# A change to a kernel

A Trainium2 kernel in raw Bass. Each change is traced through the code before it is run; then its result is given, and at the end why.

## The inputs

From the reference program:

~~~python
D_MODEL = 1024
BATCH = 1
SEQ = 512
DEPTH = 2
GRID_W = 64
CTX_LEN = 256
EPS = 1e-6
N_HEADS = 8
N_KV_HEADS = 2
GQA_GROUP = N_HEADS // N_KV_HEADS
HEAD_DIM = 64
AXIS_DIM = HEAD_DIM // 2
ATT_W = N_HEADS * HEAD_DIM
KV_W = N_KV_HEADS * HEAD_DIM
ATT_SCALE = HEAD_DIM ** -0.5
ROPE_THETA = 10000.0
Q_BLOCK = 128
SC_W = 512
CONV_K = 3
HY_W = 512
HY_ORDER = 2
HY_BANDS = 16
HY_EMB = 1 + 2 * HY_BANDS
HY_FH = 64
HY_FAST_DECAY = 0.3
HY_SLOW_DECAY = 1.5
HY_DECAY_TARGET = 1e-2
PEER_HEADS = 8
PEER_NKEYS = 128
PEER_N = PEER_NKEYS * PEER_NKEYS
PEER_DK = 128
PEER_TOPK = 16
PEER_CHUNK = 128
Q0 = 0
K0 = Q0 + ATT_W
V0 = K0 + KV_W
SC0 = V0 + KV_W
HY0 = SC0 + 3 * SC_W
GT0 = HY0 + (HY_ORDER + 1) * HY_W
IN_W = GT0 + 3 * D_MODEL
kernel_name = 'hybrid_attn_conv_hyena_peer_dit'
~~~

The reference program's inputs, by name, type and shape:

~~~text
x: float32 [1, 512, 1024]
c: float32 [1, 1024]
ctx: float32 [1, 256, 1024]
c_ctx: float32 [1024]
w_mod: float32 [2, 1024, 6144]
b_mod: float32 [2, 6144]
g_norm1: float32 [2, 1024]
g_norm2: float32 [2, 1024]
w_in: float32 [2, 1024, 6912]
q_gain: float32 [2, 64]
k_gain: float32 [2, 64]
sc_conv_w: float32 [2, 3, 512]
hy_conv_w: float32 [2, 3, 1536]
hy_conv_b: float32 [2, 1536]
hy_w1: float32 [2, 33, 64]
hy_b1: float32 [2, 64]
hy_f1: float32 [2, 64]
hy_w2: float32 [2, 64, 64]
hy_b2: float32 [2, 64]
hy_f2: float32 [2, 64]
hy_w3: float32 [2, 64, 2048]
hy_decay: float32 [2, 2, 512]
hy_bias: float32 [2, 2, 512]
w_br_att: float32 [2, 512, 1024]
w_br_sc: float32 [2, 512, 1024]
w_br_hy: float32 [2, 512, 1024]
w_out: float32 [2, 1024, 1024]
peer_wq: float32 [2, 1024, 1024]
peer_subkeys: float32 [2, 8, 2, 128, 64]
peer_u: float32 [2, 16384, 1024]
peer_v: float32 [2, 16384, 1024]
g_final: float32 [1024]
~~~

## The kernel

This version passes the check below. Parts that the changes do not touch are left out, as marked.

~~~python
# ... lines 1 to 3 stand in the diff
import concourse.bass as bass
from concourse import mybir
F32 = mybir.dt.float32
F32R = mybir.dt.float32r
U32 = mybir.dt.uint32
I32 = mybir.dt.int32
ALU = mybir.AluOpType
ACT = mybir.ActivationFunctionType
AX = mybir.AxisListType
P = 128
D = 1024
DEPTH = 2
L_LAT, L_CTX = 512, 256
T_ALL = L_LAT + L_CTX
KD = D // P
NT_LAT, NT_CTX = L_LAT // P, L_CTX // P
NT = NT_LAT + NT_CTX
# ... lines 21 to 24 left out
W_BR = 512
KB_BR = W_BR // P
# ... lines 27 to 52 left out
def dft_tables(length):
# ... lines 54 to 59 left out
    parts = [cos, sin, cos.T, sin.T, np.cos(ang), -np.sin(ang)]
# ... lines 61 to 75 left out
    for a, length in ((0, L_LAT), (4, L_CTX)):
# ... lines 77 to 83 left out
class Steps:
    def __init__(self, eng, sem):
        self.eng, self.sem, self.n = eng, sem, 0
# ... lines 87 to 90 left out
    def wait(self, n=None):
        self.eng.wait_ge(self.sem, self.n if n is None else n)
class Phase:
    count = 0
    def __init__(self, nc, gathers=False):
        self.nc, self.sems, self.gathers = nc, [], gathers
        Phase.count += 1
        self.tag = f"p{Phase.count}"
    def sem(self, name):
        s = self.nc.alloc_semaphore(f"{name}_{self.tag}")
        self.sems.append(s)
        return s
    def __enter__(self):
        self.stack = ExitStack()
        self.block = self.stack.enter_context(self.nc.Block(no_gpsimd_drain=self.gathers))
# ... lines 106 to 111 left out
class Chip:
    def __init__(self, nc, ctx, io):
        self.nc, self.io = nc, io
        self.arena_at, self.views = (nc.sbuf_base + 31) // 32 * 32, {}
        self.arena = ctx.enter_context(nc.sbuf_tensor("arena", [P, 204 * 256], F32))
# ... lines 117 to 129 left out
        self.xs = self.at(0, NT, D)
        self.hT = self.own(24, KD, T_ALL)
        self.hT_low = self.rounded(24, KD, T_ALL)
        self.hT_high = self.rounded(176, KD, T_ALL)
    def at(self, kib, *shape):
        n = int(np.prod(shape))
        v = self.arena[:, int(kib * 256):int(kib * 256) + n]
        return self._shaped(v, shape)
# ... lines 138 to 146 left out
    def warm_up(self, ph, pe, times, bank=7):
        warmed = ph.sem("warmed")
        for _ in range(times):
            last = self.nc.tensor.matmul(self.psum[:, bank * 512:bank * 512 + P], self.ident[:], self.ones[:],
                                         start=True, stop=True)
        last.then_inc(warmed, 1)
        pe.wait_ge(warmed, 1)
# ... lines 154 to 160 left out
    def bank(self, b, width=512, parts=P):
        return self.psum[0:parts, b * 512:b * 512 + width]
def phase_load(c):
    nc, io = c.nc, c.io
# ... lines 165 to 168 left out
        def _(sp):
            sp.dma_start(c.cond[:], io["cond"]).then_inc(cond_in, 16)
        @ph.block.gpsimd
        def _(pool):
            nc.gpsimd.memset(c.ident[:], 0.0).then_inc(made, 1)
            pool.wait_ge(made, 1)
            nc.gpsimd.affine_select(out=c.ident[:], in_=c.ident[:], compare_op=ALU.not_equal, fill=1.0,
                                    base=0, pattern=[[-1, P]], channel_multiplier=1).then_inc(made, 1)
        @ph.block.vector
        def _(dve):
            nc.vector.memset(c.ones[:], 1.0).then_inc(made_ones, 1)
        @ph.block.scalar
        def _(act):
            act.wait_ge(cond_in, 16)
            nc.scalar.activation(c.cond[:], c.cond[:], ACT.Silu).then_inc(cond_done, 1)
# ... lines 184 to 187 left out
class SplitRing:
    def __init__(self, c, ph, blocks, at=48, slots=4, ahead=0, high_at=None):
# ... lines 190 to 212 left out
    def split(self, eng, engine=None, blocks=None, done=None):
        nc = self.c.nc
        for n in range(self.ahead, len(self.blocks)) if blocks is None else blocks:
            s, kt = n % self.slots, self.blocks[n][1]
            eng.wait_ge(self.high_ready, n - self.ahead + 1)
            split(nc, engine or nc.gpsimd, self.high[:, s, 0:kt], self.low[:, s, 0:kt],
                  self.raw[:, s, 0:kt]).then_inc(self.ready if done is None else done, 1)
# ... lines 220 to 226 left out
    def parts(self, n):
        return self.high[:, n % self.slots], self.low[:, n % self.slots]
class Mixing:
    def __init__(self, c, apart):
        self.c, self.apart = c, apart
        if apart:
# ... lines 233 to 239 stand in the diff
            self.hidden, self.mlp_at = c.at(124, T), (197, 199, 193, 201, 203, 203.25)
            self.hTc, self.hTc_low, self.hTc_high = (
                c.own(24, KD, L_CTX), c.rounded(24, KD, L_CTX), c.rounded(32, KD, L_CTX))
            self.qT, self.kT, self.vK = c.at(116, PAIRS, T), c.at(124, KV_HEADS, T_ALL), c.at(96, NT, P)
            self.qkv_at = (168, 173, 178, 183, 185, 190, 192.5, 192.75)
# ... lines 245 to 251 stand in the diff
            self.hT, self.hT_low, self.hT_high = c.hT, c.hT_low, c.hT_high
            self.vN, self.x1N, self.x2T = c.at(116, NT, W_BR), c.at(128, NT, W_BR), c.at(140, KB_BR, T)
            self.ysc, self.yhy = c.own(92, KB_BR, T), c.own(104, KB_BR, T)
            self.cgs, self.cx, self.yc = c.at(152, 2, T), c.at(158, 2, T), c.at(164, 2, T)
            self.uu, self.mirror = c.at(170, 2, T), c.at(104, 2, T // 2)
            self.hidden, self.mlp_at = c.at(107, T), (160, 163, 166, 172, 176, 176.25)
# ... lines 258 to 264 stand in the diff
        self.y_low = [c.rounded(at, KB_BR, T) for at in ys_at]
        self.y_high = [c.rounded(at, KB_BR, T) for at in y_high_at]
        self.yT = self.ys[0]
    def h_of(self, t):
        if self.apart and t >= NT_LAT:
# ... lines 270 to 278 stand in the diff
            return self.spectrum(nt, order)[0:2]
        return self.c.at(170, nt, W_BR), self.c.at(178, nt, W_BR)
class Experts:
    SUM_LAG, FETCH = 2, 3
# ... lines 283 to 290 left out
        self.n_all = len(tiles) * self.per_tile
# ... lines 292 to 309 left out
        self.parts = iter(())
    def sem(self, name):
        s = self.c.nc.alloc_semaphore(f"expert_{name}_{Phase.count}")
        self.sems.append(s)
        return s
# ... lines 315 to 322 left out
        for _ in self.topk(dve, 0):
# ... lines 324 to 397 left out
    def wait(self, dve, apart=False):
# ... lines 399 to 509 left out
    def __init__(self, experts=None, first=0, last=0, steps=1):
        self.experts, self.first, self.n, self.steps = experts, first, last - first, steps
    def place(self, s, part=0, parts=1):
        return self.first + self.n * (s * parts + part + 1) // (self.steps * parts)
    def tensor(self, pe, s, part=0, parts=1):
        if self.experts:
            self.experts.sum_up(pe, self.place(s, part, parts))
    def vector(self, dve, s):
        if self.experts:
            self.experts.dot(dve, self.place(s))
    def scalar(self, act, s):
        if self.experts:
            self.experts.weigh(act, self.place(s))
    def gpsimd(self, pool, s):
        if self.experts:
            self.experts.gather(pool, self.place(s))
class FilterMlp:
    def __init__(self, c, ph, layer, width, at):
        self.c, self.layer, self.width = c, layer, width
# ... lines 529 to 535 left out
        io, layer = self.c.io, self.layer
# ... lines 537 to 552 left out
    def vector(self, dve, i):
        c, b = self.c, C_FIL + 2 * i
        dve.wait_ge(self.summed, i + 1)
        at = (2 + (0 if self.width == L_LAT else 2 * i)) * 512
        c.nc.vector.tensor_scalar(self.a[0:FH, i], c.psum[0:FH, at:at + self.width], c.cols[0:FH, b:b + 1],
                                  c.cols[0:FH, b + 1:b + 2], ALU.add, ALU.mult).then_inc(self.shifted, 1)
# ... lines 559 to 582 left out
    def scalar(self, act, i, hidden):
        act.wait_ge(self.reduced, i + 1)
        out = hidden if i else self.h1
        self.c.nc.scalar.activation(out[0:FH, 0:self.width], self.r[0:FH], ACT.Sin).then_inc(self.sined, 1)
def phase_mod(c, layer, lay):
    nc, io = c.nc, c.io
# ... lines 589 to 599 left out
    with Phase(nc) as ph:
# ... lines 601 to 606 left out
        w_split, hi_ready, halves_done, kept, turned, cols_in, cond_split, dve_done = (ph.sem(s) for s in (
# ... lines 608 to 617 left out
        def _(sp):
            sp.dma_start(c.cols[:], io["cols"][layer]).then_inc(cols_in, 16)
            mlp.sync(sp)
            for n in range(2 * chunks):
                if n >= RAW:
                    sp.wait_ge(w_split, n - RAW + 1)
                sp.dma_start(raw[:, n % RAW], io["w_mod"][layer][n]).then_inc(w_landed[n % RAW], 16)
                if n >= RAW and x_loads:
                    sp.dma_start(*x_loads.pop(0)).then_inc(x_in, 16)
            keep_rows(sp)
        @ph.block.scalar
        def _(act):
            def keep(q):
# ... lines 631 to 659 left out
        def _(pool):
            for i in range(2):
                for _ in mlp.gpsimd(pool, i):
                    pass
# ... lines 664 to 727 left out
def phase_mod_beside(c, layer, lay, share, moves):
    nc, io = c.nc, c.io
    HALF = KD // 2
    SLOTS = 3
    n_all = 2 * (6 * D // 512)
# ... lines 733 to 737 left out
    with Phase(nc, gathers=True) as ph:
        mlp = FilterMlp(c, ph, layer, L_LAT, lay.mlp_at)
        w_landed = [ph.sem(f"w_landed{s}") for s in range(SLOTS)]
        low_dve, low_pool, hi_ready, halves_done, kept, turned, cols_in, cond_split, dve_done = (ph.sem(s) for s in (
            "low_by_vector", "low_by_gpsimd", "high_ready", "halves_done", "rows_kept", "rows_turned", "cols_landed",
            "cond_split", "dve_steps"))
        moved = ph.sem("moved")
# ... lines 745 to 752 left out
        def _(sp):
            sp.dma_start(c.cols[:], io["cols"][layer]).then_inc(cols_in, 16)
            mlp.sync(sp)
            for n in range(n_all):
                if n >= SLOTS:
                    sp.wait_ge(halves_done, n - SLOTS + 1)
                sp.dma_start(raw[n % SLOTS], io["w_mod"][layer][n]).then_inc(w_landed[n % SLOTS], 16)
                if n < len(moves):
                    sp.dma_start(*moves[n]).then_inc(moved, 16)
            sp.wait_ge(moved, 16 * len(moves))
            keep_rows(sp)
        @ph.block.scalar
        def _(act):
            def keep(q):
# ... lines 767 to 783 left out
        def _(pool):
            angles = iter(())
            for n in range(n_all):
                if n % 2:
                    pool.wait_ge(hi_ready, n + 1)
                    split(nc, nc.gpsimd, high[n % SLOTS], low[n % SLOTS], raw[n % SLOTS]).then_inc(low_pool, 1)
                if n in (3, 14):
                    angles = mlp.gpsimd(pool, n // 14)
                next(angles, None)
                share.gpsimd(pool, n)
# ... lines 794 to 884 left out
        def _(sp):
            ring.load(sp, None)
        @ph.block.gpsimd
        def _(pool):
            ring.split(pool, blocks=range(4))
        @ph.block.scalar
        def _(act):
            for j, (k, s) in enumerate(jobs):
                act.wait_ge(value, j + 1)
                nc.scalar.activation(c.hT_high[:, k, span[s]], c.hT[:, k, span[s]], ACT.Copy).then_inc(high, 1)
                if j % 2 and j // 2 < 6:
                    ring.round_one(act, j // 2)
# ... lines 897 to 911 left out
        def _(pe):
            for j, (k, s) in enumerate(jobs):
                if j >= 8:
                    pe.wait_ge(value, j - 7)
                for i, t in enumerate(range(NT_LAT) if s == 0 else range(NT_LAT, NT)):
                    last = nc.tensor.transpose(c.psum[:, (j % 8) * 512 + i * P:(j % 8) * 512 + (i + 1) * P],
                                               xn[:, t, k * P:(k + 1) * P], c.ident[:])
                last.then_inc(turned, 1)
def phase_norm1_apart(c, tiles, s, into, xn, junk, ring_of, by_vector, share, moves=()):
# ... lines 921 to 923 left out
    with Phase(nc, gathers=share.experts is not None) as ph:
# ... lines 925 to 927 left out
        turned, high, value, low, moved = (ph.sem(x) for x in (
            "transposed", "high_ready", "value_ready", "low_ready", "moved"))
        @ph.block.sync
        def _(sp):
            ring.load(sp, None)
            for dst, src in moves:
                sp.dma_start(dst, src).then_inc(moved, 16)
            if moves:
                sp.wait_ge(moved, 16 * len(moves))
        @ph.block.gpsimd
        def _(pool):
            share.gpsimd(pool, 0)
            for k in range(KD):
                share.gpsimd(pool, k + 1)
                if 2 <= k < blocks + 2 and k - 2 not in by_vector:
                    ring.split(pool, blocks=(k - 2,))
# ... lines 944 to 978 left out
        def _(pe):
            share.tensor(pe, 0)
            pe.wait_ge(steps, 1 + n_tiles)
            for k in range(KD):
                if k >= 4:
                    pe.wait_ge(value, k - 3)
                for i in range(n_tiles):
                    last = nc.tensor.transpose(c.psum[:, (k % 4) * 512 + i * P:(k % 4) * 512 + (i + 1) * P],
                                               xn[i][:, k * P:(k + 1) * P], c.ident[:])
                last.then_inc(turned, 1)
                share.tensor(pe, k + 1)
def phase_qkv(c, layer, full, lay, moves=()):
    nc, io = c.nc, c.io
    qT, kT, vN = lay.qT, lay.kT, lay.vK
    sizes = ((2, 640), (2, 640), (2, 640), (2, 256), (4, 320), (640,), (2, 16), (2, 16))
    sqb, qn, qr, kd, tmp, gain, ssq, rr = (c.at(at, *size) for at, size in zip(lay.qkv_at, sizes))
    w = c.rounded(72, 6, KD, P), c.rounded(48, 6, KD, P)
    tiles = list(range(NT))
    with Phase(nc) as ph:
# ... lines 998 to 1000 left out
        qk_read, moved = ph.sem("qk_psum_read"), ph.sem("moved")
# ... lines 1002 to 1004 left out
        def _(sp):
            sp.dma_start(gain, io["gains"][layer:layer + 1].to_broadcast([P, 640])).then_inc(gain_in, 16)
            for dst, src in moves:
                sp.dma_start(dst, src).then_inc(moved, 16)
            if moves:
                sp.wait_ge(moved, 16 * len(moves))
        @ph.block.tensor
        def _(pe):
            def project(t):
# ... lines 1014 to 1017 left out
                parts, at = lay.h_of(t)
# ... lines 1019 to 1045 left out
        def _(act):
            def keep(t):
# ... lines 1048 to 1128 left out
def phase_attention(c, layer, full, lay):
    nc = c.nc
    qT, kT, vN, prob, pT, yT = lay.qT, lay.kT, lay.vK, lay.prob, lay.pT, lay.yT
# ... lines 1132 to 1139 left out
    with Phase(nc) as ph:
        scored, maxed, exped, normed, turned, kept, summed, y_kept, steps = (ph.sem(s) for s in (
# ... lines 1142 to 1147 left out
        def _(sp):
            ring.load(sp, None)
        @ph.block.gpsimd
        def _(pool):
            ring.prepare(pool)
# ... lines 1153 to 1213 left out
        def _(act):
            def keep(u):
# ... lines 1216 to 1255 left out
def feature_job(c, w, at, width, kt, rhs, ahead=None, after=None):
# ... lines 1257 to 1269 left out
def phase_conv_branches(c, layer):
    nc, io = c.nc, c.io
    width = T_ALL
    streams = [(0, L_LAT), (L_LAT, L_CTX)]
    nt = width // P
    ysc = c.own(92, KB_BR, T_ALL)
    x2T = c.at(140, KB_BR, T_ALL)
    vN, x1N = c.at(116, NT, W_BR), c.at(128, NT, W_BR)
# ... lines 1278 to 1287 left out
    with Phase(nc) as ph:
        ring = SplitRing(c, ph, conv_blocks(c, layer), ahead=4)
        restored, proj, a_done, cx_ready, sc_done, conv_done, turned, kept, steps = (ph.sem(s) for s in (
# ... lines 1291 to 1302 left out
        def _(sp):
            ring.load(sp, proj)
        def restore(eng, ks):
            for k in ks:
                eng.tensor_tensor(c.hT[:, k], c.hT_low[:, k].bitcast(F32), c.hT_high[:, k].bitcast(F32), ALU.add).then_inc(restored, 1)
        @ph.block.gpsimd
        def _(pool):
            ring.split(pool)
            pool.wait_ge(proj, len(jobs))
            restore(nc.gpsimd, range(5, KD))
        @ph.block.tensor
        def _(pe):
            def turn(m):
                pe.wait_ge(mirrored, len(halves) * (m + 1))
                if m >= 1:
                    pe.wait_ge(kept, m)
# ... lines 1319 to 1325 left out
            for n in range(len(jobs)):
# ... lines 1327 to 1329 left out
                feature_job(c, ring.parts(n), 1024 * (n % SLOTS), width, KD, (c.hT_high, c.hT_low)).then_inc(proj, 1)
# ... lines 1331 to 1337 left out
        def _(act):
            def keep(m):
                kind, j, _ = jobs[turns[m]]
                act.wait_ge(turned, m + 1)
                nc.scalar.activation((vN if kind == 0 else x1N)[:, 0:nt, j * P:(j + 1) * P],
                                     c.psum[:, TB:TB + nt * P].rearrange("p (t q) -> p t q", q=P), ACT.Copy).then_inc(kept, 1)
# ... lines 1344 to 1352 left out
            for n, (kind, j, b) in enumerate(jobs):
# ... lines 1354 to 1358 left out
                elif kind == "xs":
# ... lines 1360 to 1362 left out
                    nc.scalar.activation(yc[:, j % 2, 0:width], cx[:, j % 2, 0:width], ACT.Copy,
                                         scale=cols(C_SCW, 1, j, KB_BR)).then_inc(a_done, 1)
# ... lines 1365 to 1386 left out
        def _(dve):
            st = Steps(dve, steps)
            for n, (kind, j, b) in enumerate(jobs):
# ... lines 1390 to 1401 left out
                elif kind != "cg":
                    out = x2T[:, j] if kind == 2 else uu[:, turns.index(n) % 2]
                    i = kind * KB_BR + j
                    dve.wait_ge(a_done, acts[n])
# ... lines 1406 to 1412 stand in the diff
    vN, x1N, x2 = lay.vN, lay.x1N, lay.x2
    cgs, cx, yc, uu, mirror = lay.cgs, lay.cx, lay.yc, lay.uu, lay.mirror
    jobs = conv_jobs()
    H0 = 3 * KB_BR
    turns = [n for n, x in enumerate(jobs) if x[0] in (0, 1)]
    acts = [sum(x[0] != "bg" for x in jobs[:n + 1]) for n in range(len(jobs))]
    SLOTS, TB = 3, 3 * 512
    AHEAD = 3
    STORE_LAG = 4
    with Phase(nc, gathers=True) as ph:
# ... lines 1423 to 1428 stand in the diff
            return c.cols[:, i:i + 1]
        def psum_read(n):
            kind, j, _ = jobs[n]
            return {"cg": (a_done, acts[n]), "xs": (cx_ready, j + 1), "bg": (sc_done, j + 1)}.get(
                kind, (conv_done, n - H0 + 1))
        def slot(n):
            return c.bank(n % SLOTS)
        @ph.block.sync
        def _(sp):
            def store(n):
                kind, j, _ = jobs[n]
                if kind == "bg":
                    sp.wait_ge(sc_done, j + 1)
                    sp.dma_start(keep_ysc[:, j], yc[:, j % 2]).then_inc(sc_stored[j % 2], 16)
# ... lines 1443 to 1448 stand in the diff
                    sp.dma_start(ring.raw[:, n % AHEAD], ring.blocks[n][0]).then_inc(ring.landed[n % AHEAD], 16)
                if n >= STORE_LAG:
                    store(n - STORE_LAG)
# ... lines 1452 to 1457 stand in the diff
                share.gpsimd(pool, n)
                if AHEAD <= n + AHEAD - 1 < len(jobs):
                    ring.split(pool, blocks=(n + AHEAD - 1,))
        @ph.block.tensor
        def _(pe):
            def turn(m):
                pe.wait_ge(mirrored, m + 1)
                if m >= 1:
                    pe.wait_ge(kept, m)
# ... lines 1467 to 1471 left out
            for n in range(len(jobs)):
# ... lines 1473 to 1475 left out
                feature_job(c, ring.parts(n), 512 * (n % SLOTS), width, KD, (lay.hT_high, lay.hT_low),
                            after=lambda k: share.tensor(pe, n, k, KD)).then_inc(proj, 1)
# ... lines 1478 to 1485 left out
        def _(act):
            def keep(m):
                kind, j, _ = jobs[turns[m]]
                act.wait_ge(turned, m + 1)
                nc.scalar.activation((vN if kind == 0 else x1N)[:, 0:nt, j * P:(j + 1) * P],
                                     c.psum[:, TB:TB + nt * P].rearrange("p (t q) -> p t q", q=P), ACT.Copy).then_inc(kept, 1)
# ... lines 1492 to 1498 left out
            for n, (kind, j, b) in enumerate(jobs):
# ... lines 1500 to 1505 left out
                elif kind == "xs":
# ... lines 1507 to 1509 left out
                    nc.scalar.activation(yc[:, j % 2], cx[:, j % 2], ACT.Copy, scale=cols(C_SCW, 1, j, KB_BR)).then_inc(a_done, 1)
                elif kind != "bg":
# ... lines 1512 to 1516 left out
                    else:
# ... lines 1518 to 1521 left out
                        else:
                            act.wait_ge(sc_done, KB_BR)
# ... lines 1524 to 1562 left out
def dft_views(c, length, at=48):
    nt, half = length // P, length // 2
    first, out = at, {}
    for name, tiles, w in (("cos", nt // 2, length), ("sin", nt // 2, length), ("cos_back", nt, half),
                           ("sin_back", nt, half), ("filter_cos", nt, length), ("filter_sin", nt, length)):
        out[name] = c.at(at, tiles, w)
        at += tiles * w / 256
    out["all"] = c.at(first, int((at - first) * 256))
    return out
def spectrum_jobs(nt):
    return [(w, f) for f in range(nt) for w in ("re", "im")] + [("top", 0)]
def phase_spectrum(c, layer, length, order, lay):
    nc, io = c.nc, c.io
    nt = length // P
    which = 0 if length == L_LAT else 1
# ... lines 1578 to 1587 left out
    with Phase(nc) as ph:
        tab_in, w3_in, dec_in, bias_in, made, abs_d, win_d, hw_d, ab_d, normed, steps, folded, sums, kept = (ph.sem(s) for s in (
# ... lines 1590 to 1592 left out
        def _(sp):
            sp.dma_start(w3[0:FH, :], io["hy_w3"][layer][:, order * 2 * W_BR:(order + 1) * 2 * W_BR]).then_inc(w3_in, 16)
            sp.dma_start(absdec, io["hy_decay"][layer][order:order + 1].to_broadcast([P, W_BR])).then_inc(dec_in, 16)
            sp.dma_start(bias[0:1, :], io["hy_bias"][layer][order:order + 1]).then_inc(bias_in, 16)
            if order == 0:
                sp.dma_start(tab["all"], io[f"dft{length}"]).then_inc(tab_in, 16)
        @ph.block.tensor
        def _(pe):
# ... lines 1601 to 1620 left out
            for n, (what, ft) in enumerate(jobs):
                if n >= 4:
                    pe.wait_ge(kept, n - 3)
                src = 1 if what == "im" else 0
# ... lines 1625 to 1647 left out
        def _(dve):
# ... lines 1649 to 1669 left out
            for n, (what, ft) in enumerate(jobs):
# ... lines 1671 to 1676 left out
                dst = kre_b if what == "top" else (kre if what == "re" else kim)[:, ft]
# ... lines 1678 to 1682 left out
    io = c.io
    return [(c.at(126, 2 * W_BR)[0:FH, :], io["hy_w3"][layer][:, order * 2 * W_BR:(order + 1) * 2 * W_BR]),
            (c.at(130, W_BR), io["hy_decay"][layer][order:order + 1].to_broadcast([P, W_BR]))]
def phase_spectrum_beside(c, layer, order, lay, share, keep):
    nc, io = c.nc, c.io
    nt, length = NT_LAT, L_LAT
# ... lines 1689 to 1691 left out
    KEPT = 4
# ... lines 1693 to 1698 left out
    with Phase(nc, gathers=True) as ph:
        tab_in, next_in, bias_in, made, abs_d, win_d, hw_d, ab_d, normed, steps, folded, sums, kept = (ph.sem(s) for s in (
# ... lines 1701 to 1705 left out
        def _(sp):
# ... lines 1707 to 1713 left out
            for n, (what, ft) in enumerate(jobs):
# ... lines 1715 to 1717 left out
                else:
                    sp.dma_start(keep[:, (nt if what == "im" else 0) + ft], kept_at[:, n % KEPT]).then_inc(stored[n % KEPT], 16)
# ... lines 1720 to 1725 left out
        def _(pe):
# ... lines 1727 to 1746 left out
            for n, (what, ft) in enumerate(jobs):
                if n >= 3:
                    pe.wait_ge(kept, n - 2)
                src = 1 if what == "im" else 0
# ... lines 1751 to 1778 left out
        def _(pool):
            for n in range(nt + len(jobs)):
                share.gpsimd(pool, n)
        @ph.block.vector
        def _(dve):
            st = Steps(dve, steps)
            def fold(t):
# ... lines 1786 to 1794 left out
                nc.vector.scalar_tensor_tensor(out=hw[:, t, W_BR:2 * W_BR], in0=hw[:, t, W_BR:2 * W_BR], scalar=-2.0,
                                               in1=hw[:, t, 0:W_BR], op0=ALU.mult, op1=ALU.add).then_inc(folded, 1)
            for t in range(nt):
# ... lines 1798 to 1800 left out
                nc.vector.tensor_tensor(hw[:, t].rearrange("p (d n) -> p d n", d=2),
                                        c.psum[:, 0:1024].rearrange("p (d n) -> p d n", d=2),
                                        win[:, t].unsqueeze(1).to_broadcast([P, 2, W_BR]), ALU.mult).then_inc(hw_d, 1)
# ... lines 1804 to 1809 left out
            for n, (what, ft) in enumerate(jobs):
                share.vector(dve, nt + n)
                rows, dst = (1, kre_b) if what == "top" else (P, kept_at[:, n % KEPT])
                wf = c.consts[0:rows, 8:9] if ft == 0 else 1.0 / length
                if what != "top" and n >= KEPT:
                    dve.wait_ge(stored[n % KEPT], 16 * (n // KEPT))
                dve.wait_ge(sums, n + 1)
                nc.vector.scalar_tensor_tensor(out=dst[0:rows], in0=c.bank(bank_of[n], 512, rows), scalar=wf, in1=rnorm[0:rows],
                                               op0=ALU.mult, op1=ALU.mult).then_inc(kept, 1)
                if n == 0:
# ... lines 1820 to 1826 stand in the diff
    tab = lay.tables(length)
    kre, kim, kre_b = lay.spectrum(nt, order)
# ... lines 1829 to 1840 stand in the diff
        def back_parts(n):
            if order == 0:
                return c.bank(B0 + 2 * (n % 2)), c.bank(B0 + 1 + 2 * (n % 2))
            bank = c.bank(B0 + n % 4, length)
            return bank[:, 0:half], bank[:, half:length]
        @ph.block.sync
        def _(sp):
            for dst, src in moves:
                sp.dma_start(dst, src).then_inc(moved, 16)
            if moves:
# ... lines 1851 to 1857 stand in the diff
                if f >= 2:
                    pe.wait_ge(read, f - 1)
                for i, (table, src) in enumerate(((tab["cos"], s if even else d), (tab["sin"], d if even else s))):
# ... lines 1861 to 1867 stand in the diff
                    pe.wait_ge(taken, 2 * (n - 1))
                for which, out in enumerate(back_parts(n)):
                    for f in range(nt):
                        y, table = (yre, tab["cos_back"]) if (f < h) == (which == 0) else (yim, tab["sin_back"])
                        if order == 0:
                            x, w = table[:, f, n * P:(n + 1) * P], y[:, f]
# ... lines 1874 to 1884 stand in the diff
                b = back_parts(n)[1]
                nc.scalar.activation(tmp[3 * (n % 2)][:, 0:W_BR if order == 0 else half], b, ACT.Copy).then_inc(b_kept, 1)
        @ph.block.vector
        def _(dve):
            st = Steps(dve, steps)
            nc.vector.tensor_tensor(d, z, image, ALU.subtract).then_inc(paired, 1)
# ... lines 1891 to 1896 stand in the diff
                    dve.wait_ge(prod, f)
                st.do(nc.vector.tensor_tensor(tmp[0], ure, kre[:, f], ALU.mult))
                st.do(nc.vector.tensor_tensor(tmp[1], uim, kim[:, f], ALU.mult))
                st.do(nc.vector.tensor_tensor(tmp[2], ure, kim[:, f], ALU.mult))
                nc.vector.tensor_tensor(tmp[3], uim, kre[:, f] if f else kre_b, ALU.mult).then_inc(read, 1)
                st.wait()
                dve.wait_ge(read, f + 1)
                st.do(nc.vector.tensor_tensor(yre[:, f], tmp[0], tmp[1], ALU.subtract))
                nc.vector.tensor_tensor(yim[:, f], tmp[2], tmp[3], ALU.add).then_inc(prod, 1)
            dve.wait_ge(prod, nt)
# ... lines 1907 to 1912 stand in the diff
                a = back_parts(n)[0]
                b = tmp[3 * (n % 2)][:, 0:width]
                dve.wait_ge(b_kept, n + 1)
                nc.vector.tensor_tensor(tmp[1][:, 0:width], a, b, ALU.add).then_inc(taken, 1)
                nc.vector.tensor_tensor(tmp[2][:, 0:width], a, b, ALU.subtract).then_inc(taken, 1)
                if order == 0:
                    outs = ((z[:, n], x1N[:, t0 + n]), (image[:, n], x1N[:, t0 + h + n]))
# ... lines 1920 to 1922 left out
                for i, (out, gate) in enumerate(outs):
                    dve.wait_ge(taken, 2 * n + 1 + i)
                    nc.vector.tensor_tensor(out, tmp[1 + i][:, 0:width], gate, ALU.mult).then_inc(kept, 1)
# ... lines 1926 to 1930 left out
def phase_merge(c, layer, lay):
    nc, io = c.nc, c.io
    width = lay.tokens
    ys, y_high, y_low = lay.ys, lay.y_high, lay.y_low
    h_high, h_low = (lay.hT_high, lay.hT_low) if lay.apart else (c.rounded(164, KD, T_ALL), c.hT_low)
    mT = c.own(lay.mT_at, KD, width)
    sig, tmp = lay.sig, lay.tmp
    gates = [(br, i) for br in range(3) for i in range(KD)]
    n_all = 2 * len(gates)
    SLOTS = 4
    AHEAD = (0, 2, KD + 2)
    with Phase(nc) as ph:
# ... lines 1943 to 1949 left out
        def _(sp):
            ring.load(sp, proj)
        @ph.block.gpsimd
        def _(pool):
            ring.split(pool)
        @ph.block.tensor
        def _(pe):
            c.warm_up(ph, pe, 14)
            for n in range(n_all):
# ... lines 1959 to 1965 left out
                else:
                    job = feature_job(c, ring.parts(n), 1024 * (n % SLOTS), width, KD, (h_high, h_low),
                                      (lambda k: pe.wait_ge(h_split, k + 1)) if n == 0 and not lay.apart else None)
# ... lines 1969 to 1972 left out
        def _(act):
            def round_y(br):
                if br == 2:
                    act.wait_ge(proj, 2 * KD)
                nc.scalar.activation(y_high[br][:, :, 0:width], ys[br][:, :, 0:width], ACT.Copy).then_inc(y_rounded, 1)
            for k in range(0 if lay.apart else KD):
                nc.scalar.activation(h_high[:, k, 0:width], c.hT[:, k, 0:width], ACT.Copy).then_inc(h_rounded, 1)
# ... lines 1980 to 1990 left out
        def _(dve):
# ... lines 1992 to 1996 left out
            for k in range(0 if lay.apart else KD):
                dve.wait_ge(h_rounded, k + 1)
                split(nc, nc.vector, h_high[:, k, 0:width], h_low[:, k, 0:width], c.hT[:, k, 0:width]).then_inc(h_split, 1)
            for g, (br, i) in enumerate(gates):
# ... lines 2001 to 2006 left out
                dst = tmp[:, g % 2, 0:width] if br else mT[:, i, 0:width]
                nc.vector.tensor_tensor(dst, sig[:, g % 2, 0:width], slot(2 * g + 1), ALU.mult).then_inc(gated, 1)
# ... lines 2009 to 2011 left out
def phase_out(c, layer, full, lay):
    nc, io = c.nc, c.io
    T = lay.tokens
    mT, m_low, m_high = c.own(lay.mT_at, KD, T), c.rounded(lay.mT_at, KD, T), c.rounded(lay.m_high_at, KD, T)
    rows = [c.at(160, D), c.at(164, D)]
    tmp = c.at(152, 2, D)
    nt = NT if full else NT_LAT
# ... lines 2019 to 2029 left out
        def _(sp):
            ring.load(sp, None)
            for s in range(streams):
                sp.dma_start(rows[s], spread_row(c, layer, GT1, s)).then_inc(gate_in[s], 16)
            for s in range(streams):
                sp.dma_start(rows_a[s], spread_row(c, layer, SC2, s)).then_inc(norm_in, 16)
                sp.dma_start(rows_b[s], spread_row(c, layer, SH2, s)).then_inc(norm_in, 16)
            sp.wait_ge(norm_in, 32 * streams)
        @ph.block.gpsimd
        def _(pool):
            ring.split(pool, blocks=(0, 1, 4, 5, 6, 7))
        @ph.block.scalar
        def _(act):
            for k in range(KD):
                nc.scalar.activation(m_high[:, k, 0:width], mT[:, k, 0:width], ACT.Copy).then_inc(m_rounded, 1)
            ring.round_ahead(act, -1, proj)
            for t in range(nt):
                act.wait_ge(steps, t + 1)
                if t >= 2:
                    act.wait_ge(sq, t - 1)
                nc.scalar.activation(junk[:, t % 2], c.xs[:, t], ACT.Square, accum_out=c.stat[:, 0, t:t + 1]).then_inc(sq, 1)
# ... lines 2051 to 2086 left out
def phase_norm2(c, layer, full):
# ... lines 2088 to 2092 left out
    with Phase(nc) as ph:
        gate_in = ph.sem("gate_landed")
        ring = SplitRing(c, ph, query_blocks(c, layer)[:4])
        _, ms, root, steps = norm_sems(ph)
        ready, turned, kept, low = (ph.sem(s) for s in ("h2_ready", "transposed", "high_kept", "low_kept"))
        @ph.block.sync
        def _(sp):
            ring.load(sp, None)
            for s in range(2 if full else 1):
                sp.dma_start(c.at(128 + 4 * s, D), spread_row(c, layer, GT2, s)).then_inc(gate_in, 16)
            sp.wait_ge(gate_in, 32 if full else 16)
        @ph.block.gpsimd
        def _(pool):
            ring.prepare(pool)
# ... lines 2107 to 2109 left out
        def _(act):
            act.wait_ge(ms, 1)
            nc.scalar.activation(c.stat[:, 1, 0:len(tiles)], c.stat[:, 1, 0:len(tiles)], ACT.Sqrt).then_inc(root, 1)
            for t in tiles:
                act.wait_ge(turned, t + 1)
                nc.scalar.activation(high[:, :, t * P:(t + 1) * P], turned_tile(t), ACT.Copy).then_inc(kept, 1)
        @ph.block.vector
        def _(dve):
            def low_part(t):
                dve.wait_ge(kept, t + 1)
# ... lines 2120 to 2133 left out
        def _(pe):
            for t in tiles:
                pe.wait_ge(ready, t + 1)
                if t >= 4:
                    pe.wait_ge(low, t - 3)
                for k in range(KD):
                    last = nc.tensor.transpose(c.psum[:, (t % 4) * 1024 + k * P:(t % 4) * 1024 + (k + 1) * P],
                                               h2N[:, t, k * P:(k + 1) * P], c.ident[:])
                last.then_inc(turned, 1)
def phase_query(c, layer, full, experts):
    nc, io = c.nc, c.io
    width = T_ALL if full else L_LAT
    nt = width // P
# ... lines 2147 to 2153 left out
    with Phase(nc, gathers=True) as ph:
        ring = SplitRing(c, ph, query_blocks(c, layer), ahead=4)
        keys_in, proj, kept, scored, score_kept, pad = (ph.sem(s) for s in (
# ... lines 2157 to 2160 left out
        def _(sp):
            ring.load(sp, proj)
            sp.dma_start(keys, io["keys"][layer]).then_inc(keys_in, 16)
        @ph.block.gpsimd
        def _(pool):
            ring.split(pool)
            pool.wait_ge(proj, PH)
            nc.gpsimd.memset(scores[:, len(units)], 0.0).then_inc(pad, 1)
            experts.start_gpsimd(pool)
        @ph.block.tensor
        def _(pe):
# ... lines 2172 to 2180 left out
            for h in range(PH):
                ring.wait(pe, h)
                if h >= 2:
                    pe.wait_ge(kept, h - 1)
                feature_job(c, ring.parts(h), 1024 * (h % 2), width, KD, (h2_high, c.hT_low)).then_inc(proj, 1)
                if h == GROUP:
                    pe.wait_ge(keys_in, 16)
                    pe.wait_ge(kept, GROUP)
                    score(0)
            pe.wait_ge(kept, PH)
# ... lines 2191 to 2193 left out
        def _(act):
            def keep(g):
# ... lines 2196 to 2199 left out
            for h in range(PH):
                ring.round_ahead(act, h, proj)
                act.wait_ge(proj, h + 1)
                nc.scalar.activation(qTs[h][:, 0:width], c.psum[:, (h % 2) * 1024:(h % 2) * 1024 + width],
                                     ACT.Copy).then_inc(kept, 1)
                if h == GROUP:
                    keep(0)
            experts.start_scalar(act)
            for g in range(1, groups):
                keep(g)
        @ph.block.vector
# ... lines 2211 to 2218 stand in the diff
        @ph.block.tensor
        def _(pe):
            experts.sum_up(pe, last)
        @ph.block.scalar
        def _(act):
            experts.weigh(act, last)
        @ph.block.vector
        def _(dve):
            experts.dot(dve, last)
def phase_final(c, out):
    nc, io = c.nc, c.io
    tiles = list(range(NT_LAT))
    gain, y = c.at(136, D), c.at(140, NT_LAT, D)
    with Phase(nc) as ph:
# ... lines 2233 to 2235 left out
        def _(act):
            act_norm(c, act, tiles, sq, ms, root)
        @ph.block.vector
        def _(dve):
            st = Steps(dve, steps)
            dve_norm(c, dve, st, tiles, sq, ms, root)
            dve.wait_ge(gain_in, 16)
            for t in tiles:
                nc.vector.scalar_tensor_tensor(out=y[:, t], in0=c.xs[:, t], scalar=c.stat[:, 0, t:t + 1], in1=gain,
                                               op0=ALU.mult, op1=ALU.mult).then_inc(ready, 1)
        @ph.block.sync
        def _(sp):
            sp.dma_start(gain, io["g_final"].to_broadcast([P, D])).then_inc(gain_in, 16)
            for t in tiles:
                sp.wait_ge(ready, t + 1)
                sp.dma_start(out[t * P:(t + 1) * P, :], y[:, t]).then_inc(stored, 16)
            sp.wait_ge(stored, 16 * NT_LAT)
def first_stages_beside(c, layer, lay, experts, at):
# ... lines 2254 to 2279 stand in the diff
        c = Chip(nc, ctx, io)
        phase_load(c)
        lay = Mixing(c, apart=False)
        phase_mod(c, 0, lay)
        phase_norm1(c, 0)
        phase_qkv(c, 0, True, lay)
        phase_attention(c, 0, True, lay)
        phase_conv_branches(c, 0)
# ... lines 2288 to 2294 stand in the diff
        experts = Experts(c, 0, range(NT), (4, 0, 4, 0, 4, 4))
        phase_query(c, 0, True, experts)
        latents = NT_LAT * experts.per_tile + 8
        phase_experts(c, experts, latents)
        lay = Mixing(c, apart=True)
        moves = first_stages_beside(c, 1, lay, experts, latents)
        phase_qkv(c, 1, False, lay, moves)
# ... lines 2302 to 2305 left out
        experts = Experts(c, 1, range(NT_LAT), (0, 4, 0, 4))
# ... lines 2307 to 2346 left out
    for length in (L_LAT, L_CTX):
        out[f"dft{length}"] = dft_tables(length)
    for layer in range(n_l):
# ... lines 2350 to 2355 left out
    arrays, io = {}, {}
    for name, a in layouts(inputs).items():
        arrays[f"in_{name}"] = a
        io[name] = nc.dram_tensor(f"in_{name}", a.shape, mybir.dt.from_np(a.dtype), kind="ExternalInput").ap()
# ... lines 2360 to 2364 left out
~~~

## The check

Each version is built for the chip and then run in the instruction-level simulator with its race detector on. The run must end, and the outputs must be finite and agree with the reference within bounds. A version can fail by a data race, a semaphore race, a deadlock, NaN or inf, wrong values, a read of memory that it has not written, or a refusal by the build. The simulator fills memory that was never written with NaN and refuses most reads of bytes that still belong to an earlier tile.

## Change 1, to the kernel above

~~~diff
--- before.py
+++ after.py
@@ -1,3 +1,4 @@
+import itertools
 import math
 from contextlib import ExitStack
 import numpy as np
@@ -233,7 +234,7 @@
             self.tokens = T = L_LAT
             self.streams = [(0, L_LAT)]
             self.hT, self.hT_low, self.hT_high = c.own(136, KD, T), c.rounded(136, KD, T), c.rounded(152, KD, T)
-            self.vN, self.x1N, self.x2T = c.at(0, NT_LAT, W_BR), c.at(8, NT_LAT, W_BR), c.at(120, KB_BR, T)
+            self.vN, self.x1N, self.x2T = c.at(0, NT_LAT, W_BR), c.at(8, NT_LAT, W_BR), c.at(8, KB_BR, T)
             self.x2, self.yhy = c.at(201, T), c.own(193, KB_BR, T)
             self.cgs, self.cx, self.yc = c.at(92, 2, T), c.at(124, 2, T), c.at(128, 2, T)
             self.uu, self.mirror = c.at(92, 2, T), c.at(124, 2, T // 2)
@@ -245,7 +246,7 @@
             self.prob, self.pT, self.soft_at = c.at(168, 4, T_ALL), c.at(48, 2, NT * L_LAT), 180
             ys_at, y_high_at = (80, 40, 193), (24, 32, 24)
             self.mT_at, self.m_high_at, self.sig, self.tmp = 116, 176, c.own(168, 2, T), c.own(172, 2, T)
-            self.conv_tmp, self.differences = (112, 114, 116, 118), 184
+            self.conv_tmp, self.differences = ((189, 191, 193, 195), (152, 154, 156, 158)), (197, 160)
         else:
             self.tokens = T = T_ALL
             self.streams = [(0, L_LAT), (L_LAT, L_CTX)]
@@ -258,7 +259,7 @@
             self.qT, self.kT, self.vK = c.at(116, PAIRS, T), c.at(128, KV_HEADS, T_ALL), c.at(134, NT, P)
             self.qkv_at = (143, 148, 153, 158, 160, 166, 169, 169.5)
             self.prob, self.pT, self.soft_at = c.at(92, 4, T_ALL), c.at(146, 2, NT * L_LAT), 170
-            self.conv_tmp, self.differences = (188, 190, 192, 194), 196
+            self.conv_tmp, self.differences = ((188, 190, 192, 194),) * 2, (196, 196)
             ys_at, y_high_at = (80, 92, 104), (152, 188, 152)
             self.mT_at, self.m_high_at, self.sig, self.tmp = 116, 168, c.own(140, 2, T), c.own(146, 2, T)
         self.ys = [c.own(at, KB_BR, T) for at in ys_at]
@@ -270,9 +271,9 @@
             return (self.hTc_high, self.hTc_low), slice((t - NT_LAT) * P, (t - NT_LAT + 1) * P)
         return (self.hT_high, self.hT_low), slice(t * P, (t + 1) * P)
     def tables(self, length):
-        return dft_views(self.c, length, at=168 if self.apart else 48)
+        return dft_views(self.c, length, at=80 if self.apart else 48)
     def spectrum(self, nt, order):
-        at = ((96, 104, 189), (16, 128, 201))[order] if self.apart else (152, 160, 168)
+        at = ((152, 160, 201), (168, 124, 96))[order] if self.apart else (152, 160, 168)
         return [self.c.at(x, *shape) for x, shape in zip(at, ((nt, W_BR), (nt, W_BR), (W_BR,)))]
     def products(self, nt, order):
         if self.apart:
@@ -1406,7 +1407,7 @@
                     dwconv(c, st, out, slot(n), streams, cols(C_HYW, 0, i, 3 * KB_BR), cols(C_HYW, 2, i, 3 * KB_BR), conv_done)
             dve.wait_ge(proj, len(jobs))
             restore(nc.vector, range(5))
-def phase_conv_beside(c, layer, lay, share, keep_ysc, keep_x2):
+def phase_conv_beside(c, layer, lay, share, keep_ysc, keep_x2, keep):
     nc = c.nc
     width, nt, half = L_LAT, NT_LAT, L_LAT // 2
     streams = [(0, L_LAT)]
@@ -1423,6 +1424,7 @@
         ring = SplitRing(c, ph, conv_blocks(c, layer), at=80, slots=AHEAD, ahead=AHEAD, high_at=189)
         proj, a_done, cx_ready, sc_done, conv_done, turned, kept, steps, mirrored = (ph.sem(s) for s in (
             "projected", "act_done", "cx_ready", "sc_done", "conv_done", "transposed", "turned_kept", "dve_steps", "mirrored"))
+        kept_high = ph.sem("rounded_tokens_stored")
         sc_stored, x2_stored = [ph.sem(f"sc_stored{i}") for i in range(2)], ph.sem("x2_stored")
         def cols(base, tap, tile, tiles):
             i = base + tap * tiles + tile
@@ -1443,6 +1445,7 @@
                 elif kind == 2:
                     sp.wait_ge(conv_done, n - H0 + 1)
                     sp.dma_start(keep_x2[:, j], x2).then_inc(x2_stored, 16)
+            sp.dma_start(*keep).then_inc(kept_high, 16)
             for n in range(AHEAD, len(jobs) + STORE_LAG):
                 if n < len(jobs):
                     sp.wait_ge(proj, n - AHEAD + 1)
@@ -1452,6 +1455,7 @@
             for i in range(2):
                 sp.wait_ge(sc_stored[i], 16 * KB_BR // 2)
             sp.wait_ge(x2_stored, 16 * KB_BR)
+            sp.wait_ge(kept_high, 16)
         @ph.block.gpsimd
         def _(pool):
             for n in range(len(jobs)):
@@ -1820,7 +1824,7 @@
                     dve.wait_ge(kept, 1)
                     nc.vector.tensor_copy(kre_b, dst).then_inc(copied, 1)
                     dve.wait_ge(copied, 1)
-def phase_long_conv(c, length, order, lay, moves=()):
+def phase_long_conv(c, length, order, lay, share, moves=()):
     nc = c.nc
     nt, h, half = length // P, length // P // 2, length // 2
     t0 = 0 if length == L_LAT else NT_LAT
@@ -1829,12 +1833,12 @@
     vN, x1N, x2T = lay.vN, lay.x1N, lay.x2T
     yhy = lay.yhy
     yre, yim = lay.products(nt, order)
-    tmp = [c.at(x, W_BR) for x in lay.conv_tmp]
-    z, image, d = vN[:, t0:t0 + h], vN[:, t0 + h:t0 + nt], c.at(lay.differences, h, W_BR)
+    tmp = [c.at(x, W_BR) for x in lay.conv_tmp[order]]
+    z, image, d = vN[:, t0:t0 + h], vN[:, t0 + h:t0 + nt], c.at(lay.differences[order], h, W_BR)
     s = z
     n_back = h if order == 0 else KB_BR
     B0 = 0 if lay.apart else 4
-    with Phase(nc) as ph:
+    with Phase(nc, gathers=share.experts is not None) as ph:
         b_kept, paired, spec, read, prod, steps, back, taken, kept, moved = (ph.sem(x) for x in (
             "b_kept", "pairs_ready", "spectrum_ready", "spectrum_read", "product_ready", "dve_steps", "back_summed",
             "back_taken", "back_kept", "moved"))
@@ -1851,7 +1855,8 @@
                 sp.wait_ge(moved, 16 * len(moves))
         @ph.block.tensor
         def _(pe):
-            c.warm_up(ph, pe, 4, bank=3)
+            if not lay.apart:
+                c.warm_up(ph, pe, 4, bank=3)
             pe.wait_ge(paired, 2)
             for f in range(nt):
                 even = f < h
@@ -1861,7 +1866,9 @@
                     for t in range(h):
                         last = nc.tensor.matmul(c.bank(2 * (f % 2) + i), table[:, t, f * P:(f + 1) * P], src[:, t],
                                                 start=(t == 0), stop=(t == h - 1))
+                        share.tensor(pe, f, i * h + t, 2 * h + 1)
                 last.then_inc(spec, 1)
+                share.tensor(pe, f)
             pe.wait_ge(prod, nt)
             for n in range(n_back):
                 if order == 0 and n >= 2:
@@ -1874,11 +1881,20 @@
                         else:
                             x, w = y[:, f, n * P:(n + 1) * P], table[:, f, :]
                         last = nc.tensor.matmul(out, x, w, start=(f == 0), stop=(f == nt - 1))
+                        share.tensor(pe, nt + n, which * nt + f, 2 * nt + 1)
                 last.then_inc(back, 1)
+                share.tensor(pe, nt + n)
+        @ph.block.gpsimd
+        def _(pool):
+            for n in range(nt + n_back):
+                share.gpsimd(pool, n)
         @ph.block.scalar
         def _(act):
+            for f in range(nt):
+                share.scalar(act, f)
             act.wait_ge(prod, nt)
             for n in range(n_back):
+                share.scalar(act, nt + n)
                 act.wait_ge(back, n + 1)
                 if n >= 2:
                     act.wait_ge(taken, 2 * (n - 1))
@@ -1891,6 +1907,7 @@
             dve.wait_ge(paired, 1)
             nc.vector.tensor_tensor(s, z, image, ALU.add).then_inc(paired, 1)
             for f in range(nt):
+                share.vector(dve, f)
                 ure, uim = c.bank(2 * (f % 2)), c.bank(2 * (f % 2) + 1)
                 dve.wait_ge(spec, f + 1)
                 if f:
@@ -1907,6 +1924,7 @@
             lo = t0 * P
             for n in range(n_back):
                 width = W_BR if order == 0 else half
+                share.vector(dve, nt + n)
                 dve.wait_ge(back, n + 1)
                 if n:
                     dve.wait_ge(kept, 2 * n)
@@ -2211,8 +2229,15 @@
         def _(dve):
             dve.wait_ge(score_kept, 1)
             experts.start_vector(dve)
-def phase_experts(c, experts, last):
+def phase_experts(c, experts, last, moves=()):
     with Phase(c.nc, gathers=last < experts.n_all) as ph:
+        if moves:
+            moved = ph.sem("moved")
+            @ph.block.sync
+            def _(sp):
+                for dst, src in moves:
+                    sp.dma_start(dst, src).then_inc(moved, 16)
+                sp.wait_ge(moved, 16 * len(moves))
         @ph.block.gpsimd
         def _(pool):
             experts.gather(pool, last)
@@ -2254,26 +2279,28 @@
     nc, io = c.nc, c.io
     keep_x = nc.dram_tensor("keep_x", (P, NT_LAT, D), F32).ap()
     keep_ysc, keep_x2 = (nc.dram_tensor(f"keep_{x}", (P, KB_BR, L_LAT), F32).ap() for x in ("ysc", "x2"))
+    keep_h = nc.dram_tensor("keep_h", (P, KD, L_LAT), F32).ap()
     spectra = [nc.dram_tensor(f"keep_spectrum{i}", (P, 2 * NT_LAT + 1, W_BR), F32).ap() for i in range(2)]
-    x_lat = c.xs[:, 0:NT_LAT]
-    marks = [at, at + 46, at + 96, at + 146, at + 158, experts.n_all]
+    x_lat, h_high = c.xs[:, 0:NT_LAT], lay.hT_high.bitcast(F32)
+    marks = list(itertools.accumulate((at, 36, 40, 40, 10, 74, 10, 18)))
     shares = [Share(experts, a, b, n) for a, b, n in zip(marks, marks[1:], (24, 13, 13, KD + 1, 24))]
+    def parts(order):
+        kept = spectra[order]
+        return list(zip(lay.spectrum(NT_LAT, order), (kept[:, 0:NT_LAT], kept[:, NT_LAT:2 * NT_LAT], kept[:, 2 * NT_LAT])))
     phase_mod_beside(c, layer, lay, shares[0], [(keep_x, x_lat)] + filter_weights(c, layer, 0))
     for order in range(2):
         phase_spectrum_beside(c, layer, order, lay, shares[1 + order], spectra[order])
     phase_norm1_apart(c, range(NT_LAT), 0, (lay.hT, lay.hT_low, lay.hT_high), [c.xs[:, t] for t in range(NT_LAT)],
                       [c.at(at, D) for at in (124, 128)],
                       lambda ph: SplitRing(c, ph, conv_blocks(c, layer)[:3], at=80, slots=3, high_at=189), (), shares[3])
-    phase_conv_beside(c, layer, lay, shares[4], keep_ysc, keep_x2)
+    phase_conv_beside(c, layer, lay, shares[4], keep_ysc, keep_x2, (keep_h, h_high))
+    phase_experts(c, experts, marks[6], [(c.at(80, 4096), io[f"dft{L_LAT}"][:, 0:4096])] + parts(0))
+    phase_long_conv(c, L_LAT, 0, lay, Share(experts, marks[6], marks[7], NT_LAT + NT_LAT // 2), parts(1))
+    phase_long_conv(c, L_LAT, 1, lay, Share(experts, marks[7], experts.n_all, NT_LAT + KB_BR), [(lay.x2T, keep_x2)])
     experts.free()
-    def parts(order):
-        kept = spectra[order]
-        return list(zip(lay.spectrum(NT_LAT, order), (kept[:, 0:NT_LAT], kept[:, NT_LAT:2 * NT_LAT], kept[:, 2 * NT_LAT])))
     phase_norm1_apart(c, range(NT_LAT, NT), 1, (lay.hTc, lay.hTc_low, lay.hTc_high), [c.xs[:, t] for t in range(NT_LAT, NT)],
                       [c.at(at, D) for at in (112, 116)], lambda ph: qkv_ring(c, ph, layer), (4, 5), Share(),
-                      parts(0) + [(c.at(168, 4096), io[f"dft{L_LAT}"][:, 0:4096])])
-    phase_long_conv(c, L_LAT, 0, lay, parts(1) + [(lay.x2T, keep_x2), (lay.ys[1], keep_ysc)])
-    phase_long_conv(c, L_LAT, 1, lay)
+                      [(h_high, keep_h), (lay.ys[1], keep_ysc)])
     return [(x_lat, keep_x)]
 def build(nc, io, out):
     with ExitStack() as ctx:
@@ -2288,7 +2315,7 @@
         for length in (L_LAT, L_CTX):
             for order in range(2):
                 phase_spectrum(c, 0, length, order, lay)
-                phase_long_conv(c, length, order, lay)
+                phase_long_conv(c, length, order, lay, Share())
         phase_merge(c, 0, lay)
         phase_out(c, 0, True, lay)
         phase_norm2(c, 0, True)
~~~

### Trace

1. Hunks in order.
- Import of `itertools`.
- Apart layout: `x2T` moves from KiB 120 to 8, `conv_tmp` and `differences` become pairs per order, tables move from 168 to 80, and spectra move to (152, 160, 201) and (168, 124, 96).
- `phase_conv_beside`: one more DMA, `keep_h` from `hT_high`, with semaphore `kept_high`.
- `phase_long_conv`: takes `share`, drops the warm-up when apart, and gains expert work on PE, Pool, ACT and DVE.
- `phase_experts`: takes `moves` on the sync engine.
- `first_stages_beside`: new marks, both long convolutions before `experts.free()`, `x2T` loaded in the order-1 convolution, and `h_high` and `ys[1]` reloaded in the context norm.
- `build`: passes `Share()`.

2. `itertools.accumulate((at, 36, 40, 40, 10, 74, 10, 18))` yields offsets 0, 36, 76, 116, 126, 200, 210, 228, so eight marks. The `zip` takes the five step counts, and `shares[4]` ends at `marks[5]`. `phase_experts` runs to `marks[6]`, order 0 to `marks[7]`, and order 1 to `n_all`. Nothing is skipped. The value of `per_tile` is not printed, so the final remainder cannot be formed.

3. Share steps. Order 0 has nt=4, n_back=h=2, so 6 steps; order 1 has 4+4=8. Both match the constructors. In the forward loop h=2, so parts 0..3 of 5 are followed by `share.tensor(pe, f)` as the whole step. In the backward loop, `which * nt + f` runs 0..7 of 9 and then the whole step. Places never decrease and end at `first + n`.

4. Can the expert work form a cycle? DVE runs `share.vector(dve, f)` before `dve.wait_ge(spec, f + 1)`, and Pool waits on nothing from the convolution. ACT does its four forward steps before `act.wait_ge(prod, nt)`, and its backward steps before `act.wait_ge(back, n + 1)`. PE's place inside step f never exceeds the place DVE and ACT reach without PE's step-f output. The Experts bodies are left out, but the printed order gives each producer its step before it depends on PE's result.

5. Buffers of order 0, in KiB. The table load is 4096 floats, 16 KiB, hence 80..96, which covers cos, sin, cos_back and sin_back at 4 KiB each. `kre` is 152..160, `kim` 160..168, `kre_b` 201..203. `tmp` is 189..197, and the differences are 2×512×4 = 4 KiB, 197..201. `vN` is 0..8 and `x1N` 8..16. These do not overlap. The expert buffers are not printed, so overlap with those cannot be formed.

6. Does loading `kre` at 152 destroy tokens still needed? `hT_high` is 152..168. `sp.dma_start(*keep).then_inc(kept_high, 16)` copies it to DRAM in the conv phase, and `sp.wait_ge(kept_high, 16)` holds that phase open until the full 16. The load comes in the next phase. The copy only reads bytes that PE also only reads. `h_high` comes back during the context norm with `moved` waited, before merge. That closes.

7. Order 0's moves target `parts(1)`: 168..176, 124..132 and 96..98. None is among order 0's printed operands, and 96 starts exactly at the tables' end. They are used one phase later, after `sp.wait_ge(moved, 16 * len(moves))`. Closed.

8. Order 1: `tmp` is 152..160 and `differences[1]` is 160..164. They overwrite order 0's spectrum, which is dead by then. `yhy` at 193..201 overwrites order 0's `tmp` and differences, also dead. The spectrum at 168, 124 and 96 is clear of these.

9. PSUM: the forward banks are `2 * (f % 2) + i`, 0..3, and the backward banks with B0=0 are also 0..3, with `pe.wait_ge(prod, nt)` between them. The removed warm-up wrote bank 3 and waited only on its own `warmed`. No other wait goes with it.

10. `x2T` now shares 8..16 with `x1N`. Is that safe? Order 0 reads `x1N` in its gate multiplies, and order 1 starts a new phase. `x1N` appears only under `if order == 0`, so order 1's load does not disturb a live `x1N`.

11. Who writes `x2T` before order 1 reads it? Formerly `(lay.x2T, keep_x2)` was among order 0's moves, and the phase end separated it from its reader. Now it is `phase_long_conv(c, L_LAT, 1, lay, Share(...), [(lay.x2T, keep_x2)])`, the same phase that uses it. The load is `sp.dma_start(dst, src).then_inc(moved, 16)`, one DMA, target 16. The printed waiter is the sync engine's own `sp.wait_ge(moved, 16 * len(moves))`.

12. Does DVE inherit that wait? Its printed order-1 chain is `paired`, then per f `spec`, `prod`, `steps`, `read`, then `dve.wait_ge(prod, nt)`, per n `back`, `kept`, `b_kept`, and `dve.wait_ge(taken, 2 * n + 1 + i)` before `tensor_tensor(out, tmp[1 + i]..., gate, ALU.mult)`. PE waits on `paired`, `read`, `prod` and, for order 0, `taken`; ACT waits on `prod`, `back`, `taken`. None reaches `moved`. Expert semaphores belong to gathers and sums, not to this load.

13. The order-1 gate lines (1920 to 1922) are left out. `x2T` is taken from `lay` into `phase_long_conv`, has no printed use there, and is the remaining gate, so it is read there for n=0..3. A wait on `moved` in those three lines is not visible, and the diff adds none. In the earlier version the moves served only later phases, so no such wait was needed.

14. The 1 MiB load may well finish during the forward transforms, but duration is not an order. The Trainium skill's DMA page says only the full completion increment shows that the data has landed, and DVE does not wait for it. The DMA write of KiB 8..16 and DVE's gate read are therefore unordered.

15. Remaining place: the context norm moves write 152..168 and 40..48. The earlier arrangement kept both ranges intact during this phase, and the printed `xn`/junk ranges (xs 16..24, 112..120) and `hTc` (24..40) miss them. Its sync engine waits `moved`, so that closes.

16. Ranking: the one fault found is the same-phase load and use of `x2T`. It exists on every schedule for a detector that follows semaphores, even where the values come out right. The forecast is a data race in order 1 of the second layer's long convolution. The doubt is the three unseen gate lines.

Verdict before the run: it fails with a data race (chance of passing: 17 in 100).

### Result

The version failed with a data race.

~~~text
RaceCondition: Single-core race (core 0)
READ(arena) without proper synchronization with prior op WRITE(arena) that updates moved_p27 to 16, but this READ only waited on moved_p27 >= 0 since its last clear or decrement (104 increments before that are not counted). The prior op is SDMA packets on HWDGE queue of SP (qSPDynamicHW) engines 0,1,2,3,4,5,6,7,8,9,10,11,12,13,14,15 (#249 on engine 0).
Prior Instruction I-29695 :  SP DMACopy out=[dt.float32@arena_set+2048:[[52224, 128], [1, 2048]]] in=[dt.float32@keep_x2_set:[[2048, 128], [1, 2048]]] queue=qSPDynamicHW mode=Copy oob_is_err=True cce_op=AluOpType.bypass single_packet=False ant_dge_precooked=True  update:S[moved_p27]+=16
Current Instruction I-30196 : DVE TensorTensor wait:S[back_taken_p27]>=1 out=[dt.float32@view37_at_193_21806_set:[[2048, 128], [1, 256]]] in=[dt.float32@arena_set+39424:[[52224, 128], [1, 256]], dt.float32@arena_set+2048:[[52224, 128], [1, 256]]] op=AluOpType.mult  update:S[back_kept_p27]++1
~~~

## Trying a fix

Steps 11 to 13 found this: `moved_p27` is the semaphore of `keep_x2`'s load, arena offset 2048 is `x2T` at KiB 8, and I-30196 is the first order-1 gate multiply, waiting only for `back_taken_p27` at 1. DVE itself needs the full 16 before that read.

~~~diff
--- before.py
+++ after.py
@@ -1923,4 +1923,6 @@
             dve.wait_ge(prod, nt)
             lo = t0 * P
+            if order and moves:
+                dve.wait_ge(moved, 16 * len(moves))
             for n in range(n_back):
                 width = W_BR if order == 0 else half
~~~

The order-1 call passes one move, so DVE waits for all 16 increments before any gate multiply, and the load waits on no engine of the phase, so no cycle arises. Order 0's moves are not read in their phase. The calls without moves emit no wait. What remains is a fault hidden behind this one: overlap with the unprinted expert buffers, or in the context norm's reloads. That weighs less than the closed race. Chance of passing: 89 in 100.

The patched version passed the check.

The simulator's race detector reported no race in this run; the patched version was not run on a chip. The patch cures the fault: DVE now waits for the full count before the first gate. The wait need not be DVE's own, as the text before the run has it: an order after an engine that had waited for the full 16 would also do. It stands slightly early, so DVE's expert dots and its sum and difference of the first backward step no longer overlap a late load. The printed code shows no second place where a phase reads its own `moves`.

## Why change 1 failed

The rule that decides the case is that an engine reading what a DMA wrote needs an order after that DMA's data has landed, which its full completion count shows; the Trainium skill's DMA page gives the rule. Before the change, the load was among order 0's moves, so that phase's sync wait and its end lay between load and gate. A chip has the same hazard: a late load would let the gate read old `x1N` bytes.

The trace in hindsight. Steps 11 to 13 decided it and hold. Step 13 rested on the left-out gate lines; the message settles that doubt.

One step is false. Step 15 says "The earlier arrangement kept both ranges intact during this phase". That holds for 152..168, but `lay.ys[1]`, 40..48, was loaded in order 0's moves, after the context norm, so nothing was kept there. Its verdict is supported by the patched version, which keeps those moves and passed.

Step 4 leaned on left-out Experts bodies, and step 5 left the expert buffers open; the patched version shows no deadlock and no failing overlap in the simulator.

To carry over. When a load moves from an earlier phase into the phase that consumes it, check that the consuming read is ordered after the DMA's full count, by the consumer's own wait or through an engine that waited for it; for the other engines, a wait on the sync engine that signals nothing within the phase protects only what follows the phase.
